# Initialisation of the per-token scale tile and the table warm-up target around the first layer norm

A Trainium2 kernel in raw Bass, reviewed for correctness before it was run.

## The reference

~~~python
import jax, jax.numpy as jnp
from jax import lax
import numpy as np
D_MODEL = 1024
BATCH = 1
SEQ = 512
DEPTH = 1
DEC_BATCH = 8
DEC_SEQ = 1
PAST_LEN = 4096
PAGE_SIZE = 128
D_A = D_MODEL
D_B = D_MODEL
D_C = D_MODEL
K_A = 3
K_B = 31
CHUNK = 128
C_GROUPS = 8
C_HEAD = D_C // C_GROUPS
N_BRANCH = 3
SPLIT_WIDTHS = (D_A, D_A, D_A, D_B, D_B, D_C, D_C, N_BRANCH * D_MODEL)
D_IN_TOTAL = 3 * D_A + 2 * D_B + 2 * D_C + N_BRANCH * D_MODEL
N_EXPERTS = 16
N_EXPERT_GROUPS = 4
EXPERTS_PER_GROUP = N_EXPERTS // N_EXPERT_GROUPS
TOP_K = 2
D_EXPERT = D_MODEL // 2
ALPHA = (2 * DEPTH) ** 0.25
BETA = (8 * DEPTH) ** -0.25
LN_EPS = 1e-5
kernel_name = 'parallel_conv_chunkmlp_moe_decode_step'
def layer_norm(x, g, b):
    xf = x.astype(jnp.float32)
    mu = jnp.mean(xf, axis=-1, keepdims=True)
    xc = xf - mu
    var = jnp.mean(xc * xc, axis=-1, keepdims=True)
    return (xc * lax.rsqrt(var + LN_EPS) * g.astype(jnp.float32) + b.astype(jnp.float32)).astype(x.dtype)
def causal_dwconv(x_full, w):
    c = x_full.shape[-1]
    return lax.conv_general_dilated(x_full, w[:, None, :].astype(x_full.dtype), window_strides=(1,), padding='VALID',
                                    dimension_numbers=('NWC', 'WIO', 'NWC'), feature_group_count=c)
def chunk_spatial_gate(v, w_s, b_s):
    n, L, _ = v.shape
    ch = min(L, CHUNK)
    nc = -(-L // ch)
    lp = nc * ch
    if lp != L:
        v = jnp.pad(v, ((0, 0), (0, lp - L), (0, 0)))
    causal = jnp.tril(jnp.ones((ch, ch), dtype=bool))
    w = jnp.where(causal[None], w_s[:, :ch, :ch], 0).astype(v.dtype)
    vc = v.reshape(n, nc, ch, C_GROUPS, C_HEAD)
    s = jnp.einsum('gts,bcsgd->bctgd', w, vc) + jnp.swapaxes(b_s[:, :ch], 0, 1)[None, None, :, :, None].astype(v.dtype)
    return s.reshape(n, lp, D_C)[:, :L]
def token_mixer(x, ctx_a, ctx_b, w_in, conv_a_w, w_a_out, conv_b_w, conv_b_bias, norm_b_g, norm_b_b, w_b_out,
                v_norm_g, v_norm_b, w_spatial, b_spatial, w_c_out, w_o):
    z = jnp.einsum('bld,de->ble', x, w_in)
    a_bg, a_cg, a_h, b_val, b_gate, c_u, c_v, gate_pre = jnp.split(z, list(np.cumsum(SPLIT_WIDTHS)[:-1]), axis=-1)
    a_full = jnp.concatenate([ctx_a, a_cg * a_h], axis=1)
    y_a = jnp.einsum('blc,cd->bld', a_bg * causal_dwconv(a_full, conv_a_w), w_a_out)
    b_full = jnp.concatenate([ctx_b, b_val * jax.nn.sigmoid(b_gate)], axis=1)
    b_conv = causal_dwconv(b_full, conv_b_w) + conv_b_bias
    y_b = jnp.einsum('blc,cd->bld', jax.nn.silu(layer_norm(b_conv, norm_b_g, norm_b_b)), w_b_out)
    v = layer_norm(c_v, v_norm_g, v_norm_b)
    y_c = jnp.einsum('blc,cd->bld', c_u * chunk_spatial_gate(v, w_spatial, b_spatial), w_c_out)
    g_a, g_b, g_c = jnp.split(jax.nn.sigmoid(gate_pre), N_BRANCH, axis=-1)
    merged = g_a * y_a + g_b * y_b + g_c * y_c
    out = jnp.einsum('bld,de->ble', merged, w_o)
    return out, a_full[:, -(K_A - 1):], b_full[:, -(K_B - 1):], v
def moe_ffn(h, router_w, router_b, w_gate, w_up, w_down):
    n, L, d = h.shape
    t = h.reshape(n * L, d)
    logits = jnp.dot(t.astype(jnp.float32), router_w.astype(jnp.float32)) + router_b.astype(jnp.float32)
    probs = jax.nn.softmax(logits, axis=-1)
    grouped = probs.reshape(-1, N_EXPERT_GROUPS, EXPERTS_PER_GROUP)
    top_v, top_i = lax.top_k(grouped, TOP_K)
    best = jnp.argmax(jnp.sum(top_v, axis=-1), axis=-1)
    sel_v = jnp.take_along_axis(top_v, best[:, None, None], axis=1)[:, 0]
    sel_i = jnp.take_along_axis(top_i, best[:, None, None], axis=1)[:, 0] + best[:, None] * EXPERTS_PER_GROUP
    weights = sel_v / jnp.sum(sel_v, axis=-1, keepdims=True)
    gates = jnp.sum(jax.nn.one_hot(sel_i, N_EXPERTS, dtype=jnp.float32) * weights[..., None], axis=1).astype(h.dtype)
    out = jnp.zeros_like(t)
    for e in range(N_EXPERTS):
        u = jax.nn.silu(t @ w_gate[e]) * (t @ w_up[e])
        out = out + gates[:, e:e + 1] * (u @ w_down[e])
    return out.reshape(n, L, d)
def decoder_layer(x, ctx_a, ctx_b, w_in, conv_a_w, w_a_out, conv_b_w, conv_b_bias, norm_b_g, norm_b_b, w_b_out,
                  v_norm_g, v_norm_b, w_spatial, b_spatial, w_c_out, w_o, ln1_g, ln1_b, router_w, router_b,
                  expert_w_gate, expert_w_up, expert_w_down, ln2_g, ln2_b):
    m, new_a, new_b, v = token_mixer(x, ctx_a, ctx_b, w_in, conv_a_w, w_a_out, conv_b_w, conv_b_bias, norm_b_g,
                                     norm_b_b, w_b_out, v_norm_g, v_norm_b, w_spatial, b_spatial, w_c_out, w_o)
    h = layer_norm(ALPHA * x + m, ln1_g, ln1_b)
    f = moe_ffn(h, router_w, router_b, expert_w_gate, expert_w_up, expert_w_down)
    y = layer_norm(ALPHA * h + f, ln2_g, ln2_b)
    return y, new_a, new_b, v
def setup_inputs(seed: int = 0) -> dict:
    key = jax.random.key(seed)
    ks = iter(jax.random.split(key, 40))
    f32 = jnp.float32
    def nrm(shape, scale):
        return jax.random.normal(next(ks), shape, f32) * scale
    return {
        'x_prompt': nrm((BATCH, SEQ, D_MODEL), 1.0),
        'x_sample': nrm((DEC_BATCH, DEC_SEQ, D_MODEL), 1.0),
        'state_conv_a': nrm((DEPTH, DEC_BATCH, K_A - 1, D_A), 1.0),
        'state_conv_b': nrm((DEPTH, DEC_BATCH, K_B - 1, D_B), 1.0),
        'w_in': nrm((DEPTH, D_MODEL, D_IN_TOTAL), D_MODEL ** -0.5),
        'conv_a_w': nrm((DEPTH, K_A, D_A), K_A ** -0.5),
        'w_a_out': nrm((DEPTH, D_A, D_MODEL), BETA * D_A ** -0.5),
        'conv_b_w': nrm((DEPTH, K_B, D_B), K_B ** -0.5),
        'conv_b_bias': nrm((DEPTH, D_B), 0.02),
        'norm_b_g': 1.0 + nrm((DEPTH, D_B), 0.1),
        'norm_b_b': nrm((DEPTH, D_B), 0.02),
        'w_b_out': nrm((DEPTH, D_B, D_MODEL), BETA * D_B ** -0.5),
        'v_norm_g': 1.0 + nrm((DEPTH, D_C), 0.1),
        'v_norm_b': nrm((DEPTH, D_C), 0.02),
        'w_spatial': nrm((DEPTH, C_GROUPS, CHUNK, CHUNK), CHUNK ** -0.5),
        'b_spatial': 1.0 + nrm((DEPTH, C_GROUPS, CHUNK), 0.1),
        'w_c_out': nrm((DEPTH, D_C, D_MODEL), BETA * D_C ** -0.5),
        'w_o': nrm((DEPTH, D_MODEL, D_MODEL), BETA * D_MODEL ** -0.5),
        'ln1_g': 1.0 + nrm((DEPTH, D_MODEL), 0.1),
        'ln1_b': nrm((DEPTH, D_MODEL), 0.02),
        'router_w': nrm((D_MODEL, N_EXPERTS), D_MODEL ** -0.5),
        'router_b': nrm((N_EXPERTS,), 0.01),
        'expert_w_gate': nrm((DEPTH, N_EXPERTS, D_MODEL, D_EXPERT), D_MODEL ** -0.5),
        'expert_w_up': nrm((DEPTH, N_EXPERTS, D_MODEL, D_EXPERT), D_MODEL ** -0.5),
        'expert_w_down': nrm((DEPTH, N_EXPERTS, D_EXPERT, D_MODEL), BETA * D_EXPERT ** -0.5),
        'ln2_g': 1.0 + nrm((DEPTH, D_MODEL), 0.1),
        'ln2_b': nrm((DEPTH, D_MODEL), 0.02),
    }
def reference(x_prompt, x_sample, state_conv_a, state_conv_b, w_in, conv_a_w, w_a_out, conv_b_w, conv_b_bias,
              norm_b_g, norm_b_b, w_b_out, v_norm_g, v_norm_b, w_spatial, b_spatial, w_c_out, w_o, ln1_g, ln1_b,
              router_w, router_b, expert_w_gate, expert_w_up, expert_w_down, ln2_g, ln2_b):
    xp, xs = x_prompt, x_sample
    pa, pb, sa, sb, sv = [], [], [], [], []
    zero_a = jnp.zeros((xp.shape[0], K_A - 1, D_A), xp.dtype)
    zero_b = jnp.zeros((xp.shape[0], K_B - 1, D_B), xp.dtype)
    for l in range(DEPTH):
        lp = dict(w_in=w_in[l], conv_a_w=conv_a_w[l], w_a_out=w_a_out[l], conv_b_w=conv_b_w[l],
                  conv_b_bias=conv_b_bias[l], norm_b_g=norm_b_g[l], norm_b_b=norm_b_b[l], w_b_out=w_b_out[l],
                  v_norm_g=v_norm_g[l], v_norm_b=v_norm_b[l], w_spatial=w_spatial[l], b_spatial=b_spatial[l],
                  w_c_out=w_c_out[l], w_o=w_o[l], ln1_g=ln1_g[l], ln1_b=ln1_b[l], router_w=router_w,
                  router_b=router_b, expert_w_gate=expert_w_gate[l], expert_w_up=expert_w_up[l],
                  expert_w_down=expert_w_down[l], ln2_g=ln2_g[l], ln2_b=ln2_b[l])
        xp, na, nb, _ = decoder_layer(xp, zero_a, zero_b, **lp)
        pa.append(na)
        pb.append(nb)
        xs, na, nb, v = decoder_layer(xs, state_conv_a[l], state_conv_b[l], **lp)
        sa.append(na)
        sb.append(nb)
        sv.append(v)
    return (xp, xs, jnp.stack(pa), jnp.stack(pb), jnp.stack(sa), jnp.stack(sb), jnp.stack(sv))
_drawn_inputs = setup_inputs
def setup_inputs(seed=0):
    import zlib
    import numpy as np
    out = dict(_drawn_inputs(seed))
    spreads = {}
    factors = {'norm_b_b': 8.0, 'v_norm_b': 2.778, 'ln2_b': 2.816, 'conv_b_bias': 3.829}
    for name, (base, spread) in spreads.items():
        noise = np.random.default_rng([zlib.crc32(name.encode()), seed]).standard_normal(out[name].shape)
        drawn = base * np.exp(spread * noise) if base else spread * noise
        out[name] = __import__('jax').numpy.asarray(drawn.astype(out[name].dtype))
    for name, factor in factors.items():
        out[name] = (out[name] * factor).astype(out[name].dtype)
    return out
~~~

## The kernel before

This version failed with a data race:

~~~text
RaceCondition: Single-core race (core 0)
WRITE(r_tok_166) without proper synchronization with prior op WRITE(r_tok_166) which is DVE instruction #586, but this WRITE is only synchronized with DVE instructions through #585.
Prior Instruction I-9493 : DVE Memset out=[dt.float32@r_tok_166_set:[[5, 128], [1, 5]]] mode=Const constant=1065353216  update:S[std_used]++1
Current Instruction I-2310 : ACT Activation wait:S[tok_var]>=1 out=[dt.float32@r_tok_166_set:[[5, 128], [1, 4]]] in=[dt.float32@pr1_set:[[1024, 128], [2, 4]], dt.float32@eps_t_118_set:[[2, 128], [1, 1]], 1, 0] func=ActivationFunctionType.Sqrt  update:S[tok_std]++1
~~~

Parts that the change does not touch are left out, as marked.

~~~python
from contextlib import ExitStack, nullcontext
import concourse.bass as bass
from concourse import mybir
F32 = mybir.dt.float32
F32R = mybir.dt.float32r
BF16 = mybir.dt.bfloat16
I32 = mybir.dt.int32
ALU = mybir.AluOpType
ACT = mybir.ActivationFunctionType
AX = mybir.AxisListType
P = 128
D = 1024
KB = D // P
TP, TS = 512, 8
T = TP + TS
HALF = T // 2
NTB = 5
KA, KC = 3, 31
E, EF = 16, 512
FB = EF // P
GROUPS, PER_GROUP = 4, 4
CH = 4
CW = D * FB // CH
BY_POOL = {"gate": (3,), "up": (), "down": ()}
N_RING = 6
RING_AT = {"gate": (0, 1, 2, 3), "up": (4, 5, 0, 1), "down": (2, 3, 4, 5), "last": (0, 1, 2, 3)}
C = 96
PASSES = -(-T // C)
ALPHA = 2.0 ** 0.25
EPS = 1e-5
A_BG, A_CG, A_H, B_VAL, B_GATE, C_U, C_V, G_A, G_B, G_C = (D * i for i in range(10))
R_CONVB, R_CONVA, R_BIAS, R_NBG, R_NBB, R_VG, R_VB, R_L1G, R_L1B, R_STA = 0, 31, 34, 35, 36, 37, 38, 39, 40, 41
NROWS = R_STA + 2 * TS
N_S1 = 0
N_GA = N_S1 + 6 * KB
N_U = N_GA + 2 * KB
N_GC = N_U + KB
N_GB = N_GC + 2 * KB
N_WO = N_GB + 2 * KB
N_END = N_WO + KB
ROUNDS = [("rows", 1), ("sb0", 0), ("sb1", 1), ("ws0", 0), ("ws1", 1),
# ... lines 42 to 46 left out
DONE = {name: i + 1 for i, (name, _) in enumerate(ROUNDS)}
TILE = dict(ROUNDS)
BEFORE = {name: next((n for n, t in reversed(ROUNDS[:i]) if t == tile), None) for i, (name, tile) in enumerate(ROUNDS)}
# ... lines 50 to 70 left out
def build(nc, x_prompt, x_sample, state_conv_a, state_conv_b, w_in, conv_a_w, w_a_out, conv_b_w, conv_b_bias,
# ... lines 72 to 74 left out
    h_rows = nc.dram_tensor("h_rows", (T, D), F32, kind="Internal").ap()
    y_rows = nc.dram_tensor("y_rows", (PASSES * E * C, D), F32, kind="Internal").ap()
# ... lines 77 to 84 left out
    with ExitStack() as ctx:
        U = KB * T * 4
# ... lines 87 to 103 left out
        def sem(name):
            return ctx.enter_context(nc.semaphore(name))
# ... lines 106 to 125 left out
        WB = KB * EF * 4
# ... lines 127 to 156 left out
        sums = acc_a
        eps_t = sb("eps_t", [P, 2])
        rw = sb("rw", [P, KB, E])
        rb = sb("rb", [P, E])
# ... lines 161 to 187 left out
        b_logit = sb("b_logit", [P, E])
        r_tok = sb("r_tok", [P, NTB])
        stats = sb("stats", [P, 2, 2, 6])
        agg = sb("agg", [P, 2, 4])
        assert cursor[0] <= nc.sbuf_usable_end - 64, (cursor[0], nc.sbuf_usable_end)
        pr = [ctx.enter_context(nc.psum_tensor(f"pr{i}", [P, 2, 512], F32)) for i in range(2)]
        work = [ctx.enter_context(nc.psum_tensor(f"work{i}", [P, 2, 512], F32)) for i in range(2)]
# ... lines 195 to 212 left out
        centred = sem("centred")
        std_ready = sem("std_ready")
        std_used = sem("std_used")
        v_ready = sem("v_ready")
        tails_ready = sem("tails_ready")
# ... lines 218 to 239 left out
        MATRICES = ("gate", "up", "down")
# ... lines 241 to 255 left out
        READ = {"rows": (setup_done, 1), "sb0": (setup_done, 2), "sb1": (setup_done, 3),
                "ws0": (setup_done, 4), "ws1": (setup_done, 5), "meanV": (centred, 1), "varV": (std_ready, 1),
                "meanB": (centred, 2), "varB": (std_ready, 2), "meanX": (x_centred, KB),
                "tailB": (tails_ready, 1), "tailA": (tails_ready, 2), "tailV": (tails_ready, 3)}
        READ.update({f"vt{c}": (vt_ready, c + 1) for c in range(4)})
# ... lines 261 to 405 left out
        def _(pool):
# ... lines 407 to 412 left out
            pool.memset(mean_w[:], 1.0 / D)
            pool.memset(eps_t[:, 1:2], EPS / ALPHA ** 2)
            pool.memset(eps_t[:, 0:1], EPS).then_inc(const_ready, 1)
            def lower(slot, n):
                for h in range(2):
# ... lines 418 to 500 left out
        def _(act):
# ... lines 502 to 506 left out
                    k = slice(h * KB // 2, (h + 1) * KB // 2)
                    act.activation(w_hi[:, slot, k], raw[:, slot, k], ACT.Copy).then_inc(w_rounded, 1)
            def evacuate(n, src, out, func=ACT.Copy):
                act.wait_ge(proj_done, n + 3)
                act.activation(out, src[:, :, 0:HALF], func).then_inc(evacuated, 1)
            def halves(ap):
                return ap.rearrange("p (h t) -> p h t", h=2)
            act.wait_ge(x_turned, 1)
            act.activation(x_hi[:, :, TP:T], pr[1][:, 0, 0:KB * TS].rearrange("p (k s) -> p k s", s=TS), ACT.Copy).then_inc(x_rounded, 1)
            for b in range(4):
                act.wait_ge(x_turned, b + 2)
                act.activation(x_hi[:, :, b * P:(b + 1) * P], x_tile[b][:].rearrange("p h (k t) -> p (h k) t", t=P), ACT.Copy).then_inc(x_rounded, 1)
            round_w(0, 0, 0)
            def next_w(s, use, n):
                round_w(1 - s, use if s == 0 else use + 1, n + 1)
            def late_load(r):
                if r == 1:
                    act.dma_start(ws_nat[:], w_spatial[0].rearrange("g t s -> t g s")).then_inc(spatial_in, 16)
                if r == 2:
                    act.dma_start(bs[:], b_spatial[0].partition_broadcast(P)).then_inc(spatial_in, 16)
                if r == 3:
                    with nc.allow_non_contiguous_dma(reason="one weight per group"):
                        act.dma_start(w00[:].unsqueeze(2), w_spatial[0, :, 0, 0:1].partition_broadcast(P)).then_inc(spatial_in, 16)
                if r == 4:
                    act.dma_start(rw[:], router_w.rearrange("(k p) e -> p k e", p=P)).then_inc(late_in, 16)
                if r == 5:
                    act.dma_start(rb[:], router_b.partition_broadcast(P)).then_inc(late_in, 16)
            def column_block(j, with_loads=False):
                for r, (out, func, g) in enumerate(((halves(ev[0][:]), ACT.Sigmoid, 1), (halves(ev[1][:]), ACT.Copy, 1),
                                                    (None, ACT.Copy, 0), (halves(ev[2][:]), ACT.Copy, 2),
                                                    (halves(ev[3][:]), ACT.Copy, 2), (halves(ev[4][:]), ACT.Copy, 3))):
                    n = j * 6 + r
                    next_w(r % 2, j * 3 + r // 2, n)
                    if with_loads:
                        late_load(r)
                    if out is None:
                        out = v[:, bass.ds(j, 1), :].rearrange("p o (h t) -> p (o h) t", h=2)
                    else:
                        act.wait_ge(gated, j * 3 + g)
                    evacuate(n, pr[r % 2], out, func)
            column_block(0, with_loads=True)
            with act.Fori(1, KB) as j:
                column_block(j)
            def round_wo(i):
                act.wait_ge(proj_done, N_WO + i + 1)
                for h in range(2):
                    k = slice(h * KB // 2, (h + 1) * KB // 2)
                    act.wait_ge(wo_centred, KB // 2 * (h + 1))
                    act.activation(w_hi[:, i % 2, k], wo[h][:, :, i * P:(i + 1) * P], ACT.Copy).then_inc(w_rounded, 1)
            def gate_pairs(n0, m0, count, with_b=False, last=False):
                if last:
                    gate_pairs(n0, m0, count - 2)
                    n0, m0 = n0 + 2 * count - 4, m0 + count - 2
                with (nullcontext(0) if last else act.Fori(0, count // 2)) as i:
                    for b in range(2):
                        mm = i * 2 + (m0 + b)
                        for s in range(2):
                            n = i * 4 + (n0 + 2 * b + s)
                            if last and b and s:
                                round_wo(0)
                            else:
                                next_w(s, i * 2 + (n0 // 2 + b), n)
                            if s == 0:
                                act.wait_ge(gated, mm + 26)
                            evacuate(n, pr[s], halves(ev[2 * b + s][:]), ACT.Copy if s else ACT.Sigmoid)
                        if with_b:
                            act.wait_ge(b_normed, i * 2 + (b + 1))
                            act.activation(sig_b[:, bass.ds(i * 2 + b, 1), :], cb[:, bass.ds(i * 2 + b, 1), :], ACT.Sigmoid).then_inc(b_sig, 1)
            def singles(n0, m0, count):
                with act.Fori(0, count // 2) as i:
                    for s in range(2):
                        n = i * 2 + (n0 + s)
                        next_w(s, i + n0 // 2, n)
                        act.wait_ge(gated, i * 2 + (m0 + s + 26))
                        evacuate(n, pr[s], halves(ev[2 * s][:]))
            def root(name, k):
                act.wait_ge(round_done, DONE[name])
                if k:
                    act.wait_ge(std_used, k)
                act.activation(halves(std[:]), work[TILE[name]][:, :, 0:HALF], ACT.Sqrt, bias=eps_t[:, 0:1]).then_inc(std_ready, 1)
            gate_pairs(N_GA, 0, 4)
            gate_pairs(N_GA + 8, 4, 2)
            root("varV", 0)
            gate_pairs(N_GA + 12, 6, 2)
            root("varB", 1)
            for c in range(4):
                act.wait_ge(round_done, DONE[f"vt{c}"])
                act.activation(vt[:, c, :].rearrange("p (h t) -> p h t", h=2), work[TILE[f"vt{c}"]][:], ACT.Copy).then_inc(vt_ready, 1)
            for i, (name, k) in enumerate((("tailB", 38), ("tailA", 10), ("tailV", 8))):
                act.wait_ge(round_done, DONE[name])
                act.activation(tails[0:k, i, :].rearrange("p (h t) -> p h t", h=2), work[TILE[name]][0:k], ACT.Copy).then_inc(tails_ready, 1)
            act.wait_ge(tails_ready, 3)
            act.dma_start(new_b_prompt[0, 0], tails[0:30, 0, :]).then_inc(tails_out, 16)
            act.dma_start(new_b_sample[0, :, KC - 2, :], tails[30:38, 0, :]).then_inc(tails_out, 16)
            act.dma_start(new_a_prompt[0, 0], tails[0:2, 1, :]).then_inc(tails_out, 16)
            act.dma_start(new_a_sample[0, :, KA - 2, :], tails[2:10, 1, :]).then_inc(tails_out, 16)
            act.dma_start(new_v_sample[0, :, 0, :], tails[0:8, 2, :]).then_inc(tails_out, 16)
            singles(N_U, 8, 8)
            gate_pairs(N_GC, 16, 8, with_b=True)
            gate_pairs(N_GB, 24, 8, last=True)
            act.activation(r_tok[0:1, 0:1], eps_t[0:1, 0:1], ACT.Sqrt).then_inc(std_ready, 1)
            for i in range(KB):
                if i < KB - 1:
                    round_wo(i + 1)
                act.wait_ge(z_ready, i + 1)
                act.activation(ev[i % 4][:], m[:, i, :], ACT.Square).then_inc(sq_ready, 1)
            def rounded_parts(ps, kind, s, use, t, free=(), last=False, chunks=range(CH)):
                act.wait_ge(ps.landed[kind][s], use * 16 + 16)
                for i in chunks:
                    if i not in free:
                        act.wait_ge(*before_chunk(ps, kind, i, t, last))
                    act.activation(rounded(kind, i, last), chunk(kind, s, i), ACT.Copy).then_inc(ps.hi[kind], 1)
            act.wait_ge(tok_var, 1)
            tok_sq = pr[1][:, 0, 0:2 * NTB].rearrange("p (b c) -> p b c", c=2)
            act.activation(r_tok[:, 0:4].unsqueeze(2), tok_sq[:, 0:4, 0:1], ACT.Sqrt, bias=eps_t[:, 0:1]).then_inc(tok_std, 1)
            act.activation(r_tok[0:TS, 4:5].unsqueeze(2), tok_sq[0:TS, 4:5, 0:1], ACT.Sqrt, bias=eps_t[0:TS, 0:1]).then_inc(tok_std, 1)
            def h_affine(k):
                act.wait_ge(h_white, k + 1)
                act.activation(m[:, k, :], m[:, k, :], ACT.Identity, scale=par[:, k * NROWS + R_L1G:k * NROWS + R_L1G + 1],
                               bias=par[:, k * NROWS + R_L1B:k * NROWS + R_L1B + 1]).then_inc(h_ready, 1)
            for k in range(2):
                h_affine(k)
            act.wait_ge(lg_turned, 1)
            act.activation(lg[0:E, :].rearrange("p (h t) -> p h t", h=2), pr[0][0:E, :, 0:HALF], ACT.Copy).then_inc(lg_ready, 1)
            for k in range(2, KB):
                h_affine(k)
            act.wait_ge(logits_ready, 1)
            act.activation(probs[:], probs[:], ACT.Exp).then_inc(exp_ready, 1)
            for b in range(NTB):
                n = P if b < 4 else TS
                act.wait_ge(round_done, DONE[f"ht{b}"])
                act.activation(h_tok[b][:].rearrange("p (h t) -> p h t", h=2), work[TILE[f"ht{b}"]][0:n], ACT.Copy).then_inc(h_tok_ready, 1)
            rounded_parts(first, "gate", 0, 0, 0, free=range(CH))
            def tokens_in(ps, m, t):
                act.wait_ge(ps.turned, t + 2)
                act.activation(hs_hi[:, m % 2].rearrange("p (h k) t -> p h (k t)", h=2), work[0][:, :, 0:KB // 2 * C], ACT.Copy).then_inc(ps.hs_hi_ready, 1)
            def u_in(ps, t):
                act.wait_ge(ps.u_turned, t + 1)
                act.activation(u_hi[:].rearrange("p f t -> p (f t)"), pr[1][:, 0, 0:FB * C], ACT.Copy).then_inc(ps.u_hi_ready, 1)
            def rows_out(ps, t):
                act.wait_ge(ps.done["down"], t * CH + 2 * CH)
                act.wait_ge(ps.stored, t * 16 + 16)
                act.activation(y_out[:].rearrange("p (h n) -> p h n", h=2), work[1][0:C], ACT.Copy).then_inc(ps.y_ready, 1)
            def gate_silu(ps, t):
                act.wait_ge(ps.done["gate"], t * CH + CH)
                act.wait_ge(ps.u_ready, t + 1)
                act.activation(silu[:], pr[0][0:C, 0, :], ACT.Silu).then_inc(ps.silu_ready, 1)
            def expert_pass(ps, n0, uses):
                if ps is further:
                    act.wait_ge(ps.done["down"], n0 * CH + CH)
                    rounded_parts(ps, "gate", 0, uses[0], n0, free=range(CH))
                def step(e, m, i2):
                    t, s, last_s, next_s = e + n0, m % 3, (m - 1) % 3, (m + 1) % 3
                    if m == 0:
                        tokens_in(ps, 0, t)
                    rounded_parts(ps, "up", s, i2 + m // 3 + uses[s], t, free=() if m else (0, 1))
                    use = i2 + (m - 1) // 3 + uses[last_s]
                    if m:
                        rounded_parts(ps, "down", last_s, use, t - 1, chunks=(0, 1))
                    gate_silu(ps, t)
                    if m:
                        u_in(ps, t - 1)
                    if m < 15:
                        tokens_in(ps, m + 1, t + 1)
                    if m:
                        rounded_parts(ps, "down", last_s, use, t - 1, chunks=(2, 3))
                    if m < 15:
                        rounded_parts(ps, "gate", next_s, i2 + (m + 1) // 3 + uses[next_s], t + 1)
                    if m:
                        rows_out(ps, t - 1)
                each_tile(act, step)
                rounded_parts(ps, "down", 0, uses[0] + 5, n0 + (E - 1), last=True)
                u_in(ps, n0 + (E - 1))
                rows_out(ps, n0 + (E - 1))
            act.sem_inc(first.silu_ready, 1)
            act.sem_inc(first.y_ready, 1)
            act.wait_ge(h_stored, 16 * NTB)
            expert_pass(first, 0, (0, 0, 0))
            n_max = further_passes(act)
            with act.If(n_max > C):
                act.sem_inc(further.silu_ready, 1)
                act.sem_inc(further.y_ready, 1)
                with act.Fori(0, PASSES - 1) as q:
                    expert_pass(further, q * E, (q * 6, q * 5, q * 5))
                act.nop()
            with act.Else():
                act.nop()
            for b in range(NTB):
                n = P if b < 4 else TS
                s = b % 2
                act.wait_ge(var_ready, b + 1)
                act.activation(agg[0:n, s, 2:3], agg[0:n, s, 1:2], ACT.Sqrt, bias=eps_t[0:n, 1:2]).then_inc(std2_ready, 1)
                act.wait_ge(scale_ready, b + 1)
                act.activation(fin[0:n, b, :], y_a[0:n, b, :], ACT.Identity, scale=agg[0:n, s, 2:3],
                               bias=agg[0:n, s, 3:4]).then_inc(normed, 1)
        @block.tensor
        def _(pe):
            pe.sem_inc(proj_done, 2)
            pe.wait_ge(const_ready, 1)
            pe.wait_ge(xs_in, 16)
            for k in range(KB):
# ... lines 708 to 938 left out
        def _(dve):
# ... lines 940 to 948 left out
            tallies = {s: Tally(dve, s) for s in (setup_done, x_split, a_split, b_split, c_split, merged_split, conv_done,
                                                  b_normed, centred, summed, x_centred, z_ready, h_white, std_used, v_ready, spatial_read)}
            def to(s):
                return tallies[s]
# ... lines 953 to 1043 left out
            def whiten(z, k):
                dve.wait_ge(std_ready, k)
                settle()
                do(dve.reciprocal(std[:], std[:]))
                settle()
                do(dve.tensor_tensor(z[:], z[:], rep(std[:], 1, KB), ALU.mult), to(std_used))
                settle()
            def affine(z, k, g, b, tally):
                do(dve.tensor_scalar(z[:, k, :], z[:, k, :], col(k, g), col(k, b), ALU.mult, ALU.add), tally)
            def merge(n0, o, b, how):
                dve.wait_ge(evacuated, o * 2 + (n0 + 1 + 3))
                gate, prod = ev[2 * b], ev[2 * b + 1]
                if how == "first":
                    do(dve.tensor_tensor(blk(m, o), gate[:], prod[:], ALU.mult), gates)
                    return
                do(dve.tensor_tensor(gate[:], gate[:], prod[:], ALU.mult))
                settle()
                do(dve.tensor_tensor(blk(m, o), blk(m, o), gate[:], ALU.add), gates)
                if how == "last":
                    settle()
                    split(blk(m, o), blk(q_hi, o), blk(q_lo, o), to(merged_split))
                    settle()
                    do(dve.tensor_scalar(blk(m, o), blk(x_hi, o).bitcast(F32), ALPHA, None, ALU.mult))
                    settle()
                    do(dve.scalar_tensor_tensor(blk(m, o), blk(x_lo, o).bitcast(F32), ALPHA, blk(m, o), ALU.mult, ALU.add))
                    settle()
                    do(dve.tensor_tensor(sums[:], m[:, 0, :] if o == 1 else sums[:], m[:, o, :], ALU.add) if o else
                       dve.tensor_tensor(rw_b[:], rw[:], par_k[:, :, R_L1B:R_L1B + 1].to_broadcast([P, KB, E]), ALU.mult),
                       to(summed) if o == KB - 1 else chain)
            def split(z, hi, lo, tally):
                do(dve.tensor_copy(hi, z))
                settle()
                do(dve.tensor_tensor(lo, z, hi.bitcast(F32), ALU.subtract), tally)
            merge(N_GA, 0, 0, "first")
            sum_blocks(v, sums)
            merge(N_GA, 1, 1, "first")
            merge(N_GA, 2, 0, "first")
            for i in range(2):
                dve.wait_ge(round_done, DONE[f"ws{i}"])
                do(dve.tensor_copy(ws_t[:, 4 * i:4 * i + 4].rearrange("p g t -> p (g t)"), work[TILE[f"ws{i}"]][:, 0, :]), to(setup_done))
            centre("meanV", v)
            squares(v, sq)
            merge(N_GA, 3, 1, "first")
            sum_blocks(sq, sums)
            sum_blocks(cb, sums_b)
            merge(N_GA, 4, 0, "first")
            centre("meanB", cb)
            squares(cb, sq)
            merge(N_GA, 5, 1, "first")
            dve.wait_ge(std_ready, 1)
            sum_blocks(sq, sums)
            whiten(v, 1)
            for k in range(KB):
                affine(v, k, R_VG, R_VB, to(v_ready))
            merge(N_GA, 6, 0, "first")
            merge(N_GA, 7, 1, "first")
            whiten(cb, 2)
            for q in range(4):
                dve.wait_ge(round_done, DONE[f"sp{q}"])
                do(dve.tensor_tensor(v[:, 2 * q:2 * q + 2, 0:TP].rearrange("p g (c t) -> p g c t", c=4),
                                     work[TILE[f"sp{q}"]][:].rearrange("p g (c t) -> p g c t", c=4),
                                     rep(bs[:, 2 * q:2 * q + 2, :], 2, 4), ALU.add), to(spatial_read))
            do(dve.tensor_tensor(v[:, :, TP:T], v[:, :, TP:T], rep(w00[:], 2, TS), ALU.mult))
            settle()
            do(dve.tensor_tensor(v[:, :, TP:T], v[:, :, TP:T], bs[:, :, 0:1].to_broadcast([P, KB, TS]), ALU.add))
            dve.wait_ge(tails_out, 80)
            for i in range(KB):
                dve.wait_ge(evacuated, N_U + i + 3)
                settle()
                do(dve.tensor_tensor(v[:, i, :], v[:, i, :], ev[2 * (i % 2)][:], ALU.mult), gates)
                affine(cb, i, R_NBG, R_NBB, to(b_normed))
                gates.wait()
                split(v[:, i, :], q_hi[:, i, :], q_lo[:, i, :], to(c_split))
            settle()
            looped = ((chain, 6), (gates, 2), (to(b_split), 2))
            with dve.Fori(0, KB // 2) as i:
                for t, n in looped:
                    t.enter(i, n)
                for b in range(2):
                    o = i * 2 + b
                    merge(N_GC, o, b, "add")
                    dve.wait_ge(b_sig, o + 1)
                    do(dve.tensor_tensor(blk(cb, o), blk(cb, o), blk(sig_b, o), ALU.mult))
                    settle()
                    split(blk(cb, o), blk(p_hi, o), blk(p_lo, o), to(b_split))
                    settle()
                for t, _ in looped:
                    t.leave(KB // 2)
            def centre_weights(k):
                part, col_k = wo[k // 4][:, k % 4, :], w_mean[:, k:k + 1]
                do(dve.tensor_reduce(col_k, part, AX.X, ALU.add))
                settle()
                do(dve.tensor_scalar(col_k, col_k, 1.0 / D, None, ALU.mult))
                settle()
                dve.tensor_scalar(part, part, col_k, None, ALU.subtract).then_inc(wo_centred, 1)
            dve.wait_ge(late_in, 32)
            for o in range(KB):
                merge(N_GB, o, o % 2, "last")
                settle()
                if 3 <= o < 7:
                    dve.wait_ge(wo_in, 32)
                    for k in (2 * o - 6, 2 * o - 5):
                        centre_weights(k)
            dve.tensor_tensor(rw[:], rw[:], par_k[:, :, R_L1G:R_L1G + 1].to_broadcast([P, KB, E]), ALU.mult).then_inc(rw_ready, 1)
            dve.wait_ge(round_done, DONE["meanX"])
            for k in range(KB):
                mk = m[:, k, :].rearrange("p (h t) -> p h t", h=2)
                do(dve.tensor_tensor(mk, mk, work[TILE["meanX"]][:, :, 0:HALF], ALU.subtract), to(x_centred))
            for i in range(KB):
                dve.wait_ge(proj_done, N_WO + i + 3)
                to(x_centred).wait()
                mi = m[:, i, :].rearrange("p (h t) -> p h t", h=2)
                do(dve.tensor_tensor(mi, mi, pr[i % 2][:, :, 0:HALF], ALU.add), to(z_ready))
                if i >= 2:
                    dve.wait_ge(sq_ready, i)
                    settle()
                    do(dve.tensor_tensor(sums[:], ev[0][:] if i == 2 else sums[:], ev[(i - 1) % 4][:], ALU.add))
            dve.wait_ge(sq_ready, KB)
            settle()
            do(dve.tensor_tensor(sums[:], sums[:], ev[(KB - 1) % 4][:], ALU.add), to(summed))
            dve.memset(r_tok[:], 1.0).then_inc(std_used, 1)
            dve.wait_ge(tok_std, 2)
            do(dve.reciprocal(r_tok[:, 0:4], r_tok[:, 0:4]))
            do(dve.reciprocal(r_tok[0:TS, 4:5], r_tok[0:TS, 4:5]))
            settle()
            for b in range(NTB):
                n = P if b < 4 else TS
                ins = dve.tensor_scalar(diag[0:n, b, 0:n], ident[0:n, 0:n], r_tok[0:n, b:b + 1], float(D), ALU.mult, ALU.mult)
                if b < NTB - 1:
                    do(ins)
                else:
                    ins.then_inc(diag_ready, 1)
            dve.wait_ge(r_spread, 1)
            for k in range(KB):
                mk = m[:, k, :].rearrange("p (h t) -> p h t", h=2)
                do(dve.tensor_tensor(mk, mk, pr[1][:, :, 0:HALF], ALU.mult), to(h_white))
            grp = lambda t: t[:].rearrange("p b (g i) -> p (b g) i", i=PER_GROUP)
            flat = lambda t: t[:].rearrange("p b g -> p (b g)")
            over4 = lambda t: rep(flat(t), 2, PER_GROUP)
            over_e = lambda t: rep(t[:], 2, E)
            def step(ins, tally=chain):
                do(ins, tally)
                settle()
            step(dve.memset(probs[:], 0.0))
            dve.wait_ge(lg_turned, 1)
            do(dve.scalar_tensor_tensor(b_logit[:], pr[0][:, 1, 272:272 + E], float(D), rb[:], ALU.mult, ALU.add))
            dve.wait_ge(lg_transposed, 1)
            lg_tok = pr[0][:, 0, 272:272 + NTB * E].rearrange("p (b e) -> p b e", e=E)
            do(dve.tensor_tensor(probs[:, 0:4, :], lg_tok[:, 0:4, :], rep(r_tok[:, 0:4], 2, E), ALU.mult))
            step(dve.tensor_tensor(probs[0:TS, 4, :], lg_tok[0:TS, 4, :], r_tok[0:TS, 4:5].to_broadcast([TS, E]), ALU.mult))
            step(dve.tensor_tensor(probs[:], probs[:], rep(b_logit[:], 1, NTB), ALU.add))
            step(dve.tensor_reduce(s_max[:], probs[:], AX.X, ALU.max))
            step(dve.tensor_tensor(probs[:], probs[:], over_e(s_max), ALU.subtract), to_logits)
            dve.wait_ge(exp_ready, 1)
            step(dve.tensor_reduce(s_sum[:], probs[:], AX.X, ALU.add))
            step(dve.reciprocal(s_sum[:], s_sum[:]))
            step(dve.tensor_tensor(probs[:], probs[:], over_e(s_sum), ALU.mult))
            def first_of(values, top, is_first, best, n):
                step(dve.tensor_reduce(top, values, AX.X, ALU.max))
                step(dve.tensor_tensor(is_first, values, rep(top, 2, n), ALU.is_equal))
                step(dve.tensor_tensor(is_first, is_first, grp(c4)[:, 0:is_first.shape[1], :], ALU.mult))
                step(dve.tensor_reduce(best, is_first, AX.X, ALU.max))
                step(dve.tensor_tensor(is_first, is_first, rep(best, 2, n), ALU.is_equal))
            dve.wait_ge(const_ready, 3)
            first_of(grp(probs), flat(g_m1), grp(oh1), flat(g_t), PER_GROUP)
            step(dve.scalar_tensor_tensor(probs[:], oh1[:], -2.0, probs[:], ALU.mult, ALU.add))
            first_of(grp(probs), flat(g_m2), grp(oh2), flat(g_t), PER_GROUP)
            step(dve.tensor_tensor(g_t[:], g_m1[:], g_m2[:], ALU.add))
            first_of(g_t[:], s_max[:], g_best[:], s_t[:], GROUPS)
            for t in (oh1, oh2):
                do(dve.tensor_tensor(grp(t), grp(t), over4(g_best), ALU.mult))
            settle()
            do(dve.tensor_tensor(mb[:, 0:4, :], oh1[:, 0:4, :], oh2[:, 0:4, :], ALU.add))
            do(dve.tensor_tensor(mb[0:TS, 4, :], oh1[0:TS, 4, :], oh2[0:TS, 4, :], ALU.add), to_mb)
            do(dve.tensor_tensor(g_m1[:], g_m1[:], g_best[:], ALU.mult))
            step(dve.tensor_tensor(g_m2[:], g_m2[:], g_best[:], ALU.mult))
            do(dve.tensor_reduce(s_w1[:], g_m1[:], AX.X, ALU.add))
            step(dve.tensor_reduce(s_w2[:], g_m2[:], AX.X, ALU.add))
            step(dve.tensor_tensor(s_sum[:], s_w1[:], s_w2[:], ALU.add))
            step(dve.reciprocal(s_sum[:], s_sum[:]))
            step(dve.tensor_scalar(s_sum[:], s_sum[:], 1.0 / ALPHA, None, ALU.mult))
            do(dve.tensor_tensor(s_w1[:], s_w1[:], s_sum[:], ALU.mult))
            step(dve.tensor_tensor(s_w2[:], s_w2[:], s_sum[:], ALU.mult))
            pos = t1
            dve.wait_ge(round_done, DONE["pos"])
            do(dve.tensor_copy(pos[:], work[0][:, 0, 0:NTB * E].rearrange("p (b e) -> p b e", e=E)))
            step(dve.tensor_reduce(s_ps[:, 0:1], work[0][:, 0, NTB * E:(NTB + 1) * E], AX.X, ALU.max))
            do(dve.tensor_copy(count_i[:], s_ps[:, 0:1]), to_count)
            step(dve.tensor_tensor(posm[:], pos[:], mb[:], ALU.mult))
            step(dve.scalar_tensor_tensor(posm[:], mb[:], -1.0, posm[:], ALU.add, ALU.add))
            def mark(ps, e):
                dve.tensor_tensor(onehot[:], rep(iota, 1, NTB), posm[:, :, bass.ds(e, 1)].to_broadcast([P, NTB, C]),
                                  ALU.is_equal).then_inc(ps.onehot_ready, 1)
            def take_ids(ps, m, t):
                dve.wait_ge(ps.ids_mm, t + 1)
                with nc.allow_low_precision(reason="whole numbers"):
                    dve.tensor_reduce(ids[:, m % 2:m % 2 + 1], pr[1][0:C, 1, 0:2], AX.X, ALU.add).then_inc(ps.ids_ready, 1)
            def low_parts(ps, kind, s, t, chunks=range(CH), last=False):
                for i in chunks:
                    if i not in BY_POOL[kind]:
                        dve.wait_ge(ps.hi[kind], t * CH + (i + 1))
                        dve.tensor_tensor(chunk(kind, s, i, w_e_lo), chunk(kind, s, i), rounded(kind, i, last).bitcast(F32),
                                          ALU.subtract).then_inc(ps.lo_dve[kind], 1)
            def tokens_low(ps, m, t):
                dve.wait_ge(ps.hs_hi_ready, t + 1)
                part = lambda x: x[:, m % 2].rearrange("p (h k) t -> p h (k t)", h=2)
                dve.tensor_tensor(part(hs_lo), work[0][:, :, 0:KB // 2 * C], part(hs_hi).bitcast(F32), ALU.subtract).then_inc(ps.hs_lo_ready, 1)
            def gated_product(ps, t):
                dve.wait_ge(ps.silu_ready, t + 2)
                dve.wait_ge(ps.done["up"], t * CH + CH)
                dve.tensor_tensor(u[:], silu[:], pr[0][0:C, 1, :], ALU.mult).then_inc(ps.u_ready, 1)
            def u_low(ps, t):
                dve.wait_ge(ps.u_hi_ready, t + 1)
                dve.tensor_tensor(u_lo[:].rearrange("p f t -> p (f t)"), pr[1][:, 0, 0:FB * C],
                                  u_hi[:].rearrange("p f t -> p (f t)").bitcast(F32), ALU.subtract).then_inc(ps.u_lo_ready, 1)
            def expert_pass(ps, n0):
                mark(ps, 0)
                take_ids(ps, 0, n0)
                mark(ps, 1)
                low_parts(ps, "gate", 0, n0)
                take_ids(ps, 1, n0 + 1)
# ... lines 1265 to 1318 left out
            def combine(b):
# ... lines 1320 to 1328 left out
                settle()
                step(dve.bn_aggr(agg[0:n, s, 0:2], stats[0:n, s].rearrange("p h c -> p (h c)")), to_var)
                dve.wait_ge(std2_ready, b + 1)
                step(dve.reciprocal(agg[0:n, s, 2:3], agg[0:n, s, 2:3]))
                do(dve.scalar_tensor_tensor(agg[0:n, s, 3:4], agg[0:n, s, 0:1], -1.0, agg[0:n, s, 2:3], ALU.mult, ALU.mult), to_scale)
            def shift(b):
                n, s = P if b < 4 else TS, b % 2
# ... lines 1336 to 1343 left out
_INS = ['x_prompt', 'x_sample', 'state_conv_a', 'state_conv_b', 'w_in', 'conv_a_w', 'w_a_out', 'conv_b_w', 'conv_b_bias',
        'norm_b_g', 'norm_b_b', 'w_b_out', 'v_norm_g', 'v_norm_b', 'w_spatial', 'b_spatial', 'w_c_out', 'w_o', 'ln1_g', 'ln1_b',
        'router_w', 'router_b', 'expert_w_gate', 'expert_w_up', 'expert_w_down', 'ln2_g', 'ln2_b']
_OUTS = [(1, 512, 1024), (8, 1, 1024), (1, 1, 2, 1024), (1, 1, 30, 1024), (1, 8, 2, 1024), (1, 8, 30, 1024), (1, 8, 1, 1024)]
def kernel(**inputs):
# ... lines 1349 to 1354 left out
    for name in _INS:
        a = _np.ascontiguousarray(inputs[name])
        arrays[f"in_{name}_dram"] = a
        args.append(nc.dram_tensor(f"in_{name}_dram", a.shape, _mybir.dt.from_np(a.dtype), kind="ExternalInput").ap())
    for i, shape in enumerate(_OUTS):
        args.append(nc.dram_tensor(f"out_{i}_dram", shape, _mybir.dt.float32, kind="ExternalOutput").ap())
# ... lines 1361 to 1364 left out
~~~

## The change

The first layer norm takes its reciprocal deviation per token. PE puts the mean squares into `pr[1]`, ScalarE writes their roots to `r_tok`, and VectorE inverts them for `diag` and the router logits. This version initialises `r_tok` earlier on VectorE, before the residual blocks are centred, so that the final `summed` increment already covers the fill when ScalarE writes its roots. The early Sqrt that warms the activation table now writes one element of `agg`, which is not needed until the closing layer norm.

~~~diff
--- before.py
+++ after.py
@@ -603,9 +603,9 @@
             act.dma_start(new_v_sample[0, :, 0, :], tails[0:8, 2, :]).then_inc(tails_out, 16)
             singles(N_U, 8, 8)
             gate_pairs(N_GC, 16, 8, with_b=True)
             gate_pairs(N_GB, 24, 8, last=True)
-            act.activation(r_tok[0:1, 0:1], eps_t[0:1, 0:1], ACT.Sqrt).then_inc(std_ready, 1)
+            act.activation(agg[0:1, 0, 0:1], eps_t[0:1, 0:1], ACT.Sqrt).then_inc(std_ready, 1)
             for i in range(KB):
                 if i < KB - 1:
                     round_wo(i + 1)
                 act.wait_ge(z_ready, i + 1)
@@ -1143,8 +1143,9 @@
                 if 3 <= o < 7:
                     dve.wait_ge(wo_in, 32)
                     for k in (2 * o - 6, 2 * o - 5):
                         centre_weights(k)
+            do(dve.memset(r_tok[:], 1.0))
             dve.tensor_tensor(rw[:], rw[:], par_k[:, :, R_L1G:R_L1G + 1].to_broadcast([P, KB, E]), ALU.mult).then_inc(rw_ready, 1)
             dve.wait_ge(round_done, DONE["meanX"])
             for k in range(KB):
                 mk = m[:, k, :].rearrange("p (h t) -> p h t", h=2)
@@ -1160,9 +1161,8 @@
                     do(dve.tensor_tensor(sums[:], ev[0][:] if i == 2 else sums[:], ev[(i - 1) % 4][:], ALU.add))
             dve.wait_ge(sq_ready, KB)
             settle()
             do(dve.tensor_tensor(sums[:], sums[:], ev[(KB - 1) % 4][:], ALU.add), to(summed))
-            dve.memset(r_tok[:], 1.0).then_inc(std_used, 1)
             dve.wait_ge(tok_std, 2)
             do(dve.reciprocal(r_tok[:, 0:4], r_tok[:, 0:4]))
             do(dve.reciprocal(r_tok[0:TS, 4:5], r_tok[0:TS, 4:5]))
             settle()
~~~

## The check

The check is the build for the chip, then a run in the instruction-level simulator with its race detector on. The run must end, and the outputs must be finite and agree with the reference within bounds. The ways it can end:

A. it passes
B. a data race: two accesses to the same memory (SBUF, PSUM or DRAM) that nothing orders, a PSUM bank conflict among them
C. a semaphore race: a wait that different increments can meet, or an increment or clear that is not ordered with a wait and can change what the wait sees
D. deadlock or hang: instructions wait on each other for ever, whether the build finds the cycle, the simulator stops, or the run times out
E. NaN or inf turns up in an output or on the way
F. wrong values: finite, but they differ from the reference by more than the check allows
G. a read of memory that was never written or still holds another tile's data, or an access out of bounds
H. the build refuses the kernel: no space, an operand or instruction that the hardware rules do not allow, or a check of the builder such as low-precision accumulation
I. the chip stops the program with an error

## The review, before the run

**The reported race.** The old fill was DVE #586, one instruction after the final `summed` add. ACT, released by `tok_var`, was ordered only through #585. The new `do(dve.memset(r_tok[:], 1.0))` sits before `rw_ready`, the eight `x_centred` subtractions and the eight `z_ready` adds, so it lies well before #585. It also counts on `chain`, and the `settle()` after `dve.wait_ge(sq_ready, KB)` waits for it before the final `summed` add. The path memset, `summed`, PE, `tok_var`, ACT therefore orders both ACT writes of `r_tok`.

**The warm-up write.** Had it stayed in `r_tok`, it would now be unordered with the earlier memset, since DVE waits for `sq_ready` only later. It goes to `agg[0:1, 0, 0:1]` instead. The visible later users of `agg` are `bn_aggr` and the steps after it in `combine`, and the closing ScalarE steps. DVE has by then waited for `sq_ready` up to `KB`, and ACT issues those squares after the warm-up, so the write-after-write is ordered. `bn_aggr` overwrites the element, so its value does not matter. The shapes are [1, 1] on both sides, and Pool fills `eps_t` at the start.

**Semaphore counts.**
- `std_used` falls from three increments to two, one per `whiten`. The visible waits are `root("varV", 0)`, which has none, and `root("varB", 1)`, which needs 1. A wait for 3 in the omitted PE, Pool or SP code would hang. The old increment bypassed the tally, which suggests that nothing counted on it.
- `std_ready` still reaches 3. The visible waits need 1 and 2.
- `chain` gains one increment in straight-line code, outside the `looped` region, and its tally follows.
- `tok_std` gets two increments and DVE waits for 2, so both parts of `r_tok` are present before the reciprocals.

**After the old stopping point.** These steps had not been shown clean.
- `r_tok`: reciprocals in place, then `settle()`, then the `diag` reads. Column 4 is used only on rows `0:TS`, which are written.
- `diag`: five writes, with `diag_ready` on the last. The detector's "through #585" shows that it orders a whole prefix of an engine, so the four earlier writes are covered.
- `pr[1]`: ACT's read of `tok_sq` precedes `tok_std`, `diag_ready` and PE's spread, so overwriting it is safe.
- Spread: `mean_w` is 1/D and `diag` carries the factor D, so the product is the reciprocal deviation on every partition.
- `m`: the squares are finished by `sq_ready`. The router matmuls need the unscaled `m`, so PE must issue them before the spread that raises `r_spread`. That code is omitted.
- `ev` reuse: block i overwrites `ev[i % 4]` after `z_ready` i+1. DVE consumed the old contents by iteration i−2, so this is safe.
- Logits: r·(w·g)·z + w·b + rb is the right algebra. `probs` is zeroed first, so rows 8 to 127 of block 4 stay finite.

**Least trusted place.** After `lg_turned`, ACT reads `pr[0][0:E, :, 0:HALF]` and DVE reads `pr[0][:, 1, 272:272 + E]`. Nothing orders these two reads of bank 1, quadrant 0. The Trainium skill's page "PSUM — Partial Sum Buffer" says that two engines reading one bank and quadrant at once collide on the chip. Here ACT copies after two `h_affine` steps, while DVE must first finish eight multiplies of 520 columns, about 0.6 µs each. If `lg_turned` arrives by then, ACT should finish well before DVE gets there. Two reads are also not a data race. PE's transposes into bank 0 follow `lg_ready`, away from DVE's bank 1 read.

**Numerics.** The fill value is overwritten wherever `r_tok` is read, so moving it changes no result. The omitted router matmul precision is the remaining numeric risk.

Chances: A 67%, B 12%, C 2%, D 6%, E 2%, F 6%, G 3%, H 1%, I 1%.

Forecast: A

## The result

The version failed with a data race.

~~~text
RaceCondition: Single-core race (core 0)
WRITE(m_57) without proper synchronization with prior op READ(m_57) which is PE instruction #5568, but this WRITE is only synchronized with PE instructions through #5567.
Prior Instruction I-5741 :  PE Matmult out=[dt.float32@pr0_set:[[1024, 16], [1, 260]]] in=[dt.float32@m_57_set+2600:[[4160, 128], [1, 260]], dt.float32@rw_119_set+80:[[128, 128], [1, 16]]] start_tensor_calc=False stop_tensor_calc=False tile_size=(128, 32) tile_position=(0, 0) 
Current Instruction I-9509 : DVE TensorTensor out=[dt.float32@m_57_set+2600:[[4160, 128], [1, 520]]] in=[dt.float32@m_57_set+2600:[[4160, 128], [1, 520]], dt.float32@pr1_set:[[1024, 128], [512, 2], [1, 260]]] op=AluOpType.mult  update:S[h_white]++1
~~~

## The repair

A later version passed the same check. Against the failing version:

~~~diff
--- before.py
+++ after.py
@@ -1169,31 +1169,32 @@
             for b in range(NTB):
                 n = P if b < 4 else TS
                 ins = dve.tensor_scalar(diag[0:n, b, 0:n], ident[0:n, 0:n], r_tok[0:n, b:b + 1], float(D), ALU.mult, ALU.mult)
                 if b < NTB - 1:
                     do(ins)
                 else:
                     ins.then_inc(diag_ready, 1)
             dve.wait_ge(r_spread, 1)
             for k in range(KB):
+                if k == 5:
+                    dve.wait_ge(lg_turned, 1)
                 mk = m[:, k, :].rearrange("p (h t) -> p h t", h=2)
                 do(dve.tensor_tensor(mk, mk, pr[1][:, :, 0:HALF], ALU.mult), to(h_white))
             grp = lambda t: t[:].rearrange("p b (g i) -> p (b g) i", i=PER_GROUP)
             flat = lambda t: t[:].rearrange("p b g -> p (b g)")
             over4 = lambda t: rep(flat(t), 2, PER_GROUP)
             over_e = lambda t: rep(t[:], 2, E)
             def step(ins, tally=chain):
                 do(ins, tally)
                 settle()
             step(dve.memset(probs[:], 0.0))
-            dve.wait_ge(lg_turned, 1)
+            dve.wait_ge(lg_transposed, 1)
             do(dve.scalar_tensor_tensor(b_logit[:], pr[0][:, 1, 272:272 + E], float(D), rb[:], ALU.mult, ALU.add))
-            dve.wait_ge(lg_transposed, 1)
             lg_tok = pr[0][:, 0, 272:272 + NTB * E].rearrange("p (b e) -> p b e", e=E)
             do(dve.tensor_tensor(probs[:, 0:4, :], lg_tok[:, 0:4, :], rep(r_tok[:, 0:4], 2, E), ALU.mult))
             step(dve.tensor_tensor(probs[0:TS, 4, :], lg_tok[0:TS, 4, :], r_tok[0:TS, 4:5].to_broadcast([TS, E]), ALU.mult))
             step(dve.tensor_tensor(probs[:], probs[:], rep(b_logit[:], 1, NTB), ALU.add))
             step(dve.tensor_reduce(s_max[:], probs[:], AX.X, ALU.max))
             step(dve.tensor_tensor(probs[:], probs[:], over_e(s_max), ALU.subtract), to_logits)
             dve.wait_ge(exp_ready, 1)
             step(dve.tensor_reduce(s_sum[:], probs[:], AX.X, ALU.add))
             step(dve.reciprocal(s_sum[:], s_sum[:]))
~~~

## Which parts matter

Each of these was run through the same check:

- only the part of the repair at lines 1178 to 1178 (from `mk = m[:, k, :].rearrange("p (h t) -> p h t", h=2)`) of the failing version: failed with a data race ("PsumBankConflict: PSUM bank conflict (core 0): DVE READ(pr0) and the earlier Activation READ(pr0) both use PSUM bank 1, partitions 0-31, and nothing orders them: the earlier instruction is Activation instruction #374 and engine DVE is only synchronized with Activation instructions through #371. Two engines may not access one 2048-byte PSUM bank within the same 32-partition quadrant at the same time, reads included and whether or not their bytes overlap (here partitions 0-15 on Activation and 0-127 on DVE): the bank is one single-ported RAM per partition ")
- only the part of the repair at lines 1188 to 1190 (from `dve.wait_ge(lg_turned, 1)`) of the failing version: failed with a data race, as before

## Why

**The fault.** The racing lines are not in the diff. Between its last addition into `m` and the loop that multiplies `m` in place, DVE waits for only one PE signal:

`dve.wait_ge(r_spread, 1)`
`do(dve.tensor_tensor(mk, mk, pr[1][:, :, 0:HALF], ALU.mult), to(h_white))`

PE's router matmuls read the same `m`. The message gives the block. A row of `m_57` is 4160 elements, eight blocks of 520, and the offset 2600 is 5 × 520, so it is block 5. The other operand, `rw_119_set+80`, is 5 × 16, block 5 of `rw`. The 260 columns are the first half of the block.

PE #5568 is therefore the router matmul of block 5, first half. DVE is ordered with PE only through #5567, the instruction just before it. The multiplies of blocks 0 to 4 come earlier in DVE's order and drew no complaint, so `r_spread` covers the matmuls of those blocks. It does not cover block 5. The natural reading is that PE issues the spread between the router matmuls of blocks 4 and 5, but the PE code is left out.

DVE waits for `lg_turned`, on which ACT also starts reading the finished logits, only after the whole loop. By then all of `m` has been overwritten.

**What the change did.** The run got past the ACT writes of `r_tok`, so the earlier fill cured the reported race. The move of the warm-up to `agg` drew no complaint either. Both lie earlier than the multiplies and have nothing to do with the new report. The old race had stopped the previous run before this point.

**A second fault behind it.** After `lg_turned`, ACT copies `pr[0][0:E, :, 0:HALF]` while DVE reads `pr[0][:, 1, 272:272 + E]`. Both touch bank 1, partitions 0 to 15. Both engines wait for the same PE signal, and neither waits for the other. With only the first part of the repair, the check stops here with `PsumBankConflict`.

Its numbers fit the code. DVE is ordered with ACT through #371. From there `h_affine(0)` and `h_affine(1)` are two instructions, which makes the copy #374 if #371 is the second Sqrt that DVE awaits through `tok_std`.

**The repair.** `if k == 5: dve.wait_ge(lg_turned, 1)` holds the block 5 multiply until the logits are complete, so the matmuls of blocks 5 to 7 have read `m`. Blocks 0 to 4 still run early.

The other part waits for `lg_transposed` before the `b_logit` read. PE can transpose `lg` only once ACT has written it, so that wait also orders DVE after ACT's read of bank 1.

The part runs decide. The first part alone leaves the bank conflict. The second alone fails "as before", since its wait comes after the loop. Both are needed, and both add real ordering rather than silencing the check.

**Not settled.** The PE order is not printed. The failing run does not show whether PE had really finished reading by luck of timing, or whether its numbers were right up to that point.

## On a chip

The missing order is real on a chip: engines run in parallel and are ordered only by semaphores (the Trainium skill, "Trainium Architecture — The Big Picture"), so if DVE overtook PE, the router would read block 5 already scaled and give wrong logits. Whether the timing ever allows that is not shown, since DVE has five multiplies to do first. The second fault, if the two reads overlapped, can raise a collision error and return wrong data (the skill's "PSUM — Partial Sum Buffer").

## The review in hindsight

The step that failed was "PE must issue them before the spread that raises `r_spread`". That is a requirement taken as a fact. The PE code was left out, so its order could not be read, but the visible side left the point open. Between DVE's last addition into `m` and the loop its only PE wait is `r_spread`, and its wait for `lg_turned` comes after the loop. ACT places two `h_affine` calls, which need `r_spread` through `h_white`, before its own wait for `lg_turned`. That suggests logits arriving after the spread.

The second miss needed no omitted code. The review found the two reads of bank 1 and wrote "Nothing orders these two reads", then set them aside with a timing estimate and "Two reads are also not a data race." Case B names PSUM bank conflicts, and an estimate of microseconds is not an order. The run with only the first part of the repair stopped exactly there. That finding alone called for B.

It was right that the `r_tok` race was cured and that the warm-up in `agg` is safe.

## What to carry to other kernels

When a change removes the race that stopped a run, the code after that point has not been shown clean, so review it as new. For each in-place overwrite, find the signal that ends every earlier read, and check that the wait stands before the first block not otherwise covered. Two engines released by the same signal are not ordered with each other by it, and for one PSUM bank and quadrant that matters even when both only read. Time estimates do not replace a semaphore.
